# A change to a kernel

A Trainium2 kernel in raw Bass. Each change is traced through the code before it is run; then its result is given, and at the end why.

## The inputs

From the reference program:

~~~python
D_MODEL = 1024
BATCH = 1
SEQ = 1024
DEPTH = 1
DEC_BATCH = 8
DEC_SEQ = 8
PAST_LEN = 2048
PAGE_SIZE = 128
MIX_A = 512
A_GROUPS = 4
A_GW = MIX_A // A_GROUPS
CHUNK = 128
N_HEADS = 8
N_KV = 2
HEAD_DIM = 64
GQA = N_HEADS // N_KV
MIX_B = N_HEADS * HEAD_DIM
WINDOW = 128
IN_COLS = 2 * MIX_A + (N_HEADS + 2 * N_KV) * HEAD_DIM
REL_BUCKETS = 32
REL_MAX_EXACT = REL_BUCKETS // 2
REL_MAX_DIST = 128
N_MEM = 256
MEM_HEADS = 4
MEM_HEAD_DIM = 128
MEM_INNER = MEM_HEADS * MEM_HEAD_DIM
PEER_HEADS = 8
PEER_KEYS = 128
PEER_N = PEER_KEYS * PEER_KEYS
PEER_HALF = 128
PEER_QDIM = 2 * PEER_HALF
PEER_TOPK = 16
PEER_BLOCK = 128
EPS = 1e-6
kernel_name = 'hymba_gmlp_swa_peer_step'
~~~

The reference program's inputs, by name, type and shape:

~~~text
x_prompt: float32 [1, 1024, 1024]
x_sample: float32 [8, 8, 1024]
mem_prompt: float32 [1, 256, 1024]
cache_swa_k: float32 [1, 8, 128, 2, 64]
cache_swa_v: float32 [1, 8, 128, 2, 64]
cache_mem_k: float32 [1, 8, 256, 4, 128]
cache_mem_v: float32 [1, 8, 256, 4, 128]
norm_mix_g: float32 [1, 1024]
w_in: float32 [1, 1024, 1792]
ln_v_g: float32 [1, 512]
ln_v_b: float32 [1, 512]
spatial_w: float32 [1, 4, 128, 128]
spatial_b: float32 [1, 4, 128]
attn_sinks: float32 [1, 8]
rel_bias: float32 [32, 8]
norm_a_out_g: float32 [1, 512]
norm_b_out_g: float32 [1, 512]
w_out: float32 [1, 1024, 1024]
norm_mem_g: float32 [1, 1024]
norm_memsrc_g: float32 [1, 1024]
w_mq: float32 [1, 1024, 512]
w_mk: float32 [1, 1024, 512]
w_mv: float32 [1, 1024, 512]
w_mo: float32 [1, 512, 1024]
norm_ffn_g: float32 [1, 1024]
peer_wq: float32 [1, 1024, 2048]
peer_keys: float32 [1, 8, 2, 128, 128]
peer_u: float32 [1, 16384, 1024]
peer_v: float32 [1, 16384, 1024]
norm_final_g: float32 [1024]
~~~

## The kernel

This version passes the check below. Parts that the changes do not touch are left out, as marked.

~~~python
import numpy as np
import concourse.bass as bass
from concourse import mybir
from concourse.alu_op_type import AluOpType as ALU
F32 = mybir.dt.float32
F32R = mybir.dt.float32r
U32 = mybir.dt.uint32
ACT = mybir.ActivationFunctionType
AX = mybir.AxisListType
D = 1024
DC = D // 128
SEQ, DEC_B, DEC_L = 1024, 8, 8
SAMPLE = DEC_B * DEC_L
T = SEQ + SAMPLE
NT = SEQ // 128
# ... lines 16 to 21 left out
WIN = 128
SKEYS = WIN + DEC_L
NMEM, MH, MD = 256, 4, 128
MW = MH * MD
PH, PK, TOPK = 8, 128, 16
HK = PH * TOPK
NEG = -1e30
GONE = -3.0e38
# ... lines 30 to 60 stand in the diff
                      wsT, wsS, sbias, sbiasS, rel, sinks, w_mq, w_mk, w_mv, w_mo, wq, keysT, u_t, v_w,
                      consts, y, swa_kp, swa_vp, mem_k, mem_v, swa_ks, swa_vs, chunk_v):
    toep_d = nc.dram_tensor("toeplitz_rows", [NH, TOEP], F32).ap()
# ... lines 64 to 70 stand in the diff
    def sb(name, shape, dt=F32):
        size = int(np.prod(shape[1:])) * 4
        at = (cursor[0] + 31) // 32 * 32
        cursor[0] = at + size
        assert cursor[0] <= end, (name, cursor[0] - end)
        return nc.alloc_sbuf_tensor_at(name, shape, dt, offset=at)
# ... lines 77 to 119 left out
    cursor[0] = ab
# ... lines 121 to 130 left out
    cursor[0] = ab
# ... lines 132 to 138 left out
    cursor[0] = next_w
# ... lines 140 to 146 left out
    cursor[0] = at_wmq
# ... lines 148 to 150 left out
    cursor[0] = at_wmk + 4 * MW * 4
    qM = sb("qM", [128, MH, DEC_B * (SAMPLE + DEC_L)])
    assert cursor[0] <= at_mkTc
    cursor[0] = at_mkTc
    PTM = sb("PTM", [128, MH, 2, DEC_B * (SAMPLE + DEC_L)])
    xf = wmk[:, 0:2, :].rearrange("p a (b t) -> p (a b) t", t=128)
    xnc = wmk[:, 2:4, :].rearrange("p a b -> p (a b)")
    cursor[0] = common
    gs = sb("gs", [128, 2, PK, 4 * HALF])
    oneA = sb("oneA", [128, 2, 4, 128], F32R)
    plain = sb("plain", [128, 2, 4, 128])
    oneB = sb("oneB", [128, 2, 4, 2, 128], F32R)
    after_g = cursor[0]
    cursor[0] = common
# ... lines 165 to 176 stand in the diff
    cursor[0] = at_sel
    selT = sb("selT", [128, 3, TD])
# ... lines 179 to 185 left out
    sel = sb("sel", [128, 2, 3, HK])
    gsum = sb("gsum", [128, 2, PH])
    after_small = cursor[0]
# ... lines 189 to 203 stand in the diff
    vr = sb("vr", [128, 2, D])
    act_in = sb("act_in", [128, 2, TD])
    gate_in = sb("gate_in", [128, 2, TD])
    vh0 = sb("vh0", [128, QUAD, D], F32R)
    vl0 = sb("vl0", [128, QUAD, D], F32R)
# ... lines 209 to 235 stand in the diff
        return own_acc[:, t, :] if t < PICKY else acc[:, slot(t), :]
    cursor[0] = common
    yo = sb("yo", [128, 2, D])
    ysq = sb("ysq", [128, D])
    ps = nc.alloc_psum_tensor("ps", [128, 8, 512], F32)
# ... lines 241 to 243 left out
    def sem(name):
        if name not in sems:
            sems[name] = nc.alloc_semaphore(name)
        return sems[name]
    def need(e, name, value):
        if not (isinstance(value, int) and value <= 0):
            e.wait_ge(sem(name), value)
# ... lines 251 to 256 stand in the diff
    def need_again(e, name, value):
        first, had = AGAIN[name]
        e.wait_ge(sem(first), had + value)
# ... lines 260 to 278 left out
    class Drained:
# ... lines 280 to 283 left out
        def mark(self, ins):
# ... lines 285 to 290 stand in the diff
        if name not in SEEN:
            SEEN.append(name)
    def wide(ap, n):
        return ap.unsqueeze(len(ap.shape)).to_broadcast([*ap.shape, n])
    CONSTS_IN = 16 * 3
    def known(t, v):
        return isinstance(t, int) and t == v
    LAST = NT
    def pe_transposes(src, dst, p, done):
        for dc in range(DC):
            i = nc.tensor.transpose(dst[:, dc * 128:dc * 128 + p], src[0:p, dc * 128:(dc + 1) * 128],
                                    ident[0:p, 0:p])
        i.then_inc(sem(done), 1)
    def mm_sum(out, pairs, done=None):
        for k, (lhsT, rhs) in enumerate(pairs):
            i = nc.tensor.matmul(out, lhsT, rhs, start=(k == 0), stop=(k == len(pairs) - 1))
        if done:
            i.then_inc(sem(done), 1)
# ... lines 309 to 316 left out
    def last_projected(m):
        half_, dc = m // DC, m % DC
# ... lines 319 to 322 left out
    def a_pe(e, t, n):
# ... lines 324 to 327 left out
        last = isinstance(t, int) and t == LAST
        first = isinstance(t, int) and t == 0
# ... lines 330 to 427 left out
                e.wait_ge(sem("s_in"), 16)
# ... lines 429 to 478 left out
    def a_act(e, t, n):
        p = width(t)
        if t is not None:
            sample = isinstance(t, int) and t == LAST
            first = isinstance(t, int) and t == 0
            lo, hi = (WIN, 2 * WIN) if first else (0, SKEYS if sample else 2 * WIN)
# ... lines 485 to 541 left out
                e.wait_ge(sem("tokens_ws_in"), 16 * 4)
# ... lines 543 to 578 left out
    def a_dve(e, ch, t, n):
        p = width(t)
        sample = isinstance(t, int) and t == LAST
        first = isinstance(t, int) and t == 0
# ... lines 583 to 594 left out
        if t is not None:
            lo, hi = (WIN, 2 * WIN) if first else (0, SKEYS if sample else 2 * WIN)
# ... lines 597 to 734 left out
        e.wait_ge(sem("tokens_ws_in"), 16 * 4)
# ... lines 736 to 766 left out
            e.wait_ge(sem("m_w_in"), 16 * 2)
# ... lines 768 to 811 left out
    ORD = [0, NT] + list(range(1, NT))
# ... lines 813 to 859 left out
                e.wait_ge(sem("s_in"), 32)
# ... lines 861 to 912 left out
    def b_square(e, m):
        if m <= NT:
# ... lines 915 to 918 left out
            nc.scalar.activation(sq[0:mp, :], xres[0:mp, ORD[m], :], ACT.Square, accum_out=ssq[0:mp, 0:1]).then_inc(sem("b_xssq"), 1)
    def x_square_of(e, c):
# ... lines 921 to 923 left out
        e.drain()
# ... lines 925 to 931 stand in the diff
        if t == NT:
            split_high(e, 0)
# ... lines 934 to 936 left out
        if t is not None:
# ... lines 938 to 940 left out
            if ORD[t] == NT:
                e.wait_ge(sem("s_zero"), 2)
                nc.scalar.activation(own(PTM[:, 2:4, :, :].rearrange("p a b c -> p (a b) c")), own_ps(7), ACT.Copy).then_inc(sem("b_ptA"), 1)
# ... lines 944 to 987 left out
    def x_scaled(e, c):
# ... lines 989 to 991 left out
        nc.vector.tensor_scalar(xnc[0:p, :], xres[0:p, ORD[c], :], rst[0:p, 8:9], None, ALU.mult).then_inc(sem("c_xn"), 1)
    def x_gained(e, c, bank):
# ... lines 994 to 996 left out
        for k in range(2):
            i = nc.vector.tensor_tensor(xf[:, 4 * k:4 * k + 4, 0:p],
                                        ps[:, bank + k, :].rearrange("p (c t) -> p c t", t=128)[:, :, 0:p],
                                        wide(gain[:, 4, 4 * k:4 * k + 4], p), ALU.mult)
        i.then_inc(sem("c_xf"), 1)
# ... lines 1002 to 1008 stand in the diff
            x_gained(e, c, 0)
# ... lines 1010 to 1045 left out
        if t is not None:
            for k in range(2):
                c_ = slice(k * 512, k * 512 + 512)
                e.wait_ge(sem("b_out"), t * 2 + k + 1)
                nc.vector.tensor_tensor(xres[0:p, ORD[t], c_], xres[0:p, ORD[t], c_], ps[0:p, 6 + k, :], ALU.add).then_inc(sem("b_xmid"), 1)
# ... lines 1051 to 1054 left out
    def cols(t):
        return slice(t * 128, t * 128 + width(t))
# ... lines 1057 to 1086 stand in the diff
            n = 3 * c + ch
# ... lines 1088 to 1092 left out
    def picks_transposed(e, t, par):
        p = width(t)
        e.wait_ge(sem("c_sel"), t - PICKY + 1)
        e.wait_ge(sem("keys_sb"), 3 * NQB)
        e.wait_ge(sem("c_selT_turn"), t - PICKY + 1)
# ... lines 1098 to 1146 stand in the diff
    def kept(n):
        s = n % HALF * 4
        return gs[:, n // HALF % 2, :, s:s + 4]
    def gates_high(e, n):
        hf = n // HALF
        e.wait_ge(sem("c_g"), n + 1)
        if n % HALF == 0 and hf >= 2:
            e.wait_ge(sem(f"gates_out_{hf % 2}"), hf // 2 * 16)
        nc.scalar.activation(kept(n), quad_gates(n, 0), ACT.Copy).then_inc(sem("c_ghi"), 1)
    def operand_high(e, n):
        e.wait_ge(sem("c_plain"), n + 1)
        need(e, "c_g", n - 1)
        for k in range(4):
            tok = slice(4 * n + k, 4 * n + k + 1)
            i = nc.scalar.activation(oneB[:, n % 2, k, 0, :], plain[:, n % 2, k, :], ACT.Copy, scale=gh[:, tok].bitcast(F32))
        i.then_inc(sem("c_high"), 1)
    def picks_kept(e, t):
        p = width(t)
        e.wait_ge(sem("c_selt"), t - PICKY + 1)
        nc.scalar.activation(selT[:, :, dense_cols(t)], ps[:, 6, 0:384].rearrange("p (a b) -> p a b", a=3)[:, :, 0:p],
                             ACT.Copy).then_inc(sem("c_selT"), 1)
        e.wait_ge(sem("c_selT"), t - PICKY + 1)
        e.sem_inc(sem("c_selT_turn"), 1)
    def operand_next(e, n):
        if n + 2 < QUADS:
# ... lines 1172 to 1202 stand in the diff
            if PICKY + 1 <= t <= NT and j == PICK - 1:
                picks_kept(e, t - 1)
            if g == PICKED:
                picks_kept(e, NT)
                nc.scalar.activation(gh[:], selT[:, 2, :], ACT.Copy).then_inc(sem("gh_ready"), 1)
# ... lines 1208 to 1223 stand in the diff
        ch.wait()
# ... lines 1225 to 1236 left out
    def picks(e, ch, t, between):
# ... lines 1238 to 1251 left out
        nc.vector.tensor_tensor(g2, top[0:p, :, :], top[0:p, :, 0:1].to_broadcast([p, PH, TOPK]), ALU.subtract).then_inc(sem("c_cen"), 1)
# ... lines 1253 to 1263 left out
        if t < PICKY:
# ... lines 1265 to 1272 stand in the diff
        p = width(t)
# ... lines 1274 to 1277 left out
        ch(nc.vector.tensor_tensor(g2, g2, wide(gsum[0:p, 1, :], TOPK), ALU.mult))
# ... lines 1279 to 1285 stand in the diff
            if q < 2:
# ... lines 1287 to 1290 left out
        e.wait_ge(sem("keys_sb"), 3 * NQB)
# ... lines 1292 to 1296 left out
        e.wait_ge(sem("c_selT"), DT)
# ... lines 1298 to 1300 left out
        def operands(n):
            need(e, "c_g", n - 1)
# ... lines 1303 to 1335 stand in the diff
            else:
# ... lines 1337 to 1359 stand in the diff
        e.wait_ge(sem(f"v_in_{b % 2}"), (b // 2 + 1) * 16)
# ... lines 1361 to 1367 stand in the diff
        e.wait_ge(sem("gated"), b + 1)
        nc.scalar.activation(wboth(par, j)[:, 0:TD], act_in[:, b % 2, :], ACT.Copy).then_inc(sem("w_hi"), 1)
    def o_act(e):
        for b in range(QUAD, PK):
            expert_high(e, b)
        for i, t in enumerate(Y_ORDER):
# ... lines 1374 to 1448 stand in the diff
        if i == 0:
            need_again(e, "final_gain_in", 16)
        e.wait_ge(sem("y_rstd"), i + 1)
        if i >= 2:
            e.wait_ge(sem(f"y_out_{i % 2}"), i // 2 * 16)
# ... lines 1454 to 1491 stand in the diff
        def _(pool):
# ... lines 1493 to 1518 left out
            split_low(pool, 0)
# ... lines 1520 to 1526 stand in the diff
            a_act(act, None, None)
# ... lines 1528 to 1577 left out
        def _(sp):
            def load(dst, src, name):
                sp.dma_start(dst, src).then_inc(again(name), 16)
# ... lines 1581 to 1624 left out
            sp.wait_ge(sem("a_xmid"), (NT + 1) * 2)
            sp.wait_ge(sem("m_xn"), 2)
# ... lines 1627 to 1629 left out
            sp.wait_ge(sem("m_kv"), 4)
            load(mem_k.rearrange("(m p) c -> p m c", p=128), mkv[:, :, 0, :], "mem_out")
            load(mem_v.rearrange("(m p) c -> p m c", p=128), mkv[:, :, 1, :], "mem_out")
            def block_in(g):
                if g >= 2:
                    sp.wait_ge(sem("u_lo"), g - 1)
# ... lines 1636 to 1642 stand in the diff
                if t == NT:
# ... lines 1644 to 1650 stand in the diff
                    halves = QUADS // HALF
# ... lines 1652 to 1668 stand in the diff
                return hid_own.rearrange("(b a t) o -> b a (t o)", a=128, t=SP_T)[b]
            for g in range(NB):
                if g + 2 < NB:
                    block_in(g + 2)
                if g == NB - 1:
# ... lines 1674 to 1693 stand in the diff
                sp.wait_ge(sem("y_scaled"), i + 1)
                load(y[t * 128:t * 128 + width(t), :], yo[0:width(t), i % 2, :], f"y_out_{i % 2}")
            sp.wait_ge(sem("y_out_0"), (NT // 2 + 1) * 16)
            sp.wait_ge(sem("y_out_1"), NT // 2 * 16)
            for name in SEEN:
                sp.wait_ge(sem(name), 3 * (NT + 1))
# ... lines 1700 to 1723 left out
def laid_out(inp):
# ... lines 1725 to 1736 left out
    return dict(
# ... lines 1738 to 1750 left out
        u_t=l0["peer_u"].reshape(PK, PK, DC, 128).transpose(3, 1, 2, 0).reshape(128, PK, D),
# ... lines 1752 to 1769 left out
~~~

## The check

Each version is built for the chip and then run in the instruction-level simulator with its race detector on. The run must end, and the outputs must be finite and agree with the reference within bounds. A version can fail by a data race, a semaphore race, a deadlock, NaN or inf, wrong values, a read of memory that it has not written, or a refusal by the build. The simulator fills memory that was never written with NaN and refuses most reads of bytes that still belong to an earlier tile.

## Change 1, to the kernel above

~~~diff
--- before.py
+++ after.py
@@ -30,31 +30,61 @@
 EPS = 1e-6
 BUCKETS = 32
 TOEP = 384
-TG = [(0, 364), (364, 364), (728, 360)]
-NG = len(TG)
-NQB = 2 * PH
-NB = NQB + PK
-SELECT0 = NQB + 2
-PICK = 5
-PICKED = SELECT0 + PICK * (NT + 1)
-GATE0 = PICKED + 2
-PICKY = 2
+PICKY = 4
 SP_T = 128 * PICKY
 DSEQ, TD = SEQ - SP_T, T - SP_T
 DT = NT + 1 - PICKY
+OWN_CHUNKS = [(0, SP_T)]
+DENSE_CHUNKS = [(SP_T, TD // 2), (SP_T + TD // 2, TD // 2)]
+NG = len(OWN_CHUNKS) + len(DENSE_CHUNKS)
+NQB = 2 * PH
+OWN0, DENSE0 = NQB, NQB + PK
+NB = DENSE0 + PK
+SELECT0 = NQB + 2
+PICK = 11
+EXP_AT = 8
+PICKED = SELECT0 + PICK * (NT + 1)
+GATE0 = PICKED + 3
 QUADS = TD // 4
-ROWS = 4
-FIRST_ROWS = 6
-GATE1 = GATE0 + QUADS // 4
+QUADS_EACH = 2
+GATE1 = GATE0 + QUADS // QUADS_EACH
 HALF = 16
 QUAD = 4
-TURN = GATE1 + 3
+TURN = GATE1 + 8
+EARLY = [TURN, TURN + 1, TURN + 10, TURN + 11]
 NQUAD = PK // QUAD
-OGRP = 2 * DT
-O_BANKS = 7
-LAST_BANKS = 6
+ACTS = 32
+ROW_LAG = 4
+OWN_READY = DENSE0 + 4
+FIRST_ROWS = OWN_READY + 12
+KEPT_BANKS = 6
+OUT = [(NT, 0, None), (4, 0, 0), (4, 1, 1), (NT, 1, None), (5, 0, 2), (7, 0, None), (5, 1, 3), (6, 0, 4), (7, 1, None), (6, 1, 5)]
+OGRP = len(OUT)
+EACH = [k for k in range(OGRP) if OUT[k][2] is None]
 C_ID, C_FLIP, C_TRIL, C_BD, C_IOTA, C_OH, C_MASK, C_ROW = 0, 128, 256, 384, 448, 576, 960, 1344
 C_W = C_ROW + SAMPLE
+def chunks(g):
+    return OWN_CHUNKS + DENSE_CHUNKS if g < OWN0 else OWN_CHUNKS if g < DENSE0 else DENSE_CHUNKS
+def first(g):
+    return min(g, OWN0) * NG + max(0, min(g, DENSE0) - OWN0) * len(OWN_CHUNKS) + max(0, g - DENSE0) * len(DENSE_CHUNKS)
+def quads_of(g):
+    return [n for n in range((g - GATE0) * QUADS_EACH, (g - GATE0 + 1) * QUADS_EACH) if 0 <= n < QUADS]
+def rows_due(g):
+    if g < FIRST_ROWS:
+        return 0
+    early = min(g, GATE1 + 6) - FIRST_ROWS + 1
+    late = max(0, min(g, NB - 4) - GATE1 - 6)
+    return early + late * 5 // 2
+ROWS1 = rows_due(NB)
+def rows_due_out(qd, k):
+    return min(PICKY * HK, ROWS1 + (qd * OGRP + k + 1) * (PICKY * HK - ROWS1) // ((NQUAD - 2) * OGRP))
+ROWS0 = GATE1 + 7 - FIRST_ROWS
+ROW_SLOT = [i % 4 if i < ROWS0 else i % 8 if i < ROWS1 else i % 8 + (4 if i % 8 >= 4 else 0) for i in range(PICKY * HK)]
+ROW_LANE = [k if k < 4 else 4 + k % 4 for k in ROW_SLOT]
+def lane_count(i):
+    return sum(1 for j in range(i + 1) if ROW_LANE[j] == ROW_LANE[i])
+def slot_before(i):
+    return max([j for j in range(i) if ROW_LANE[j] == ROW_LANE[i]], default=-1)
 def width(t):
     return SAMPLE if isinstance(t, int) and t == NT else 128
 def hymba_step_kernel(nc, x, mem, kTc, vc, mkTc, mvc, swa_k_old, swa_v_old, gains, rows, final, w_in, w_out,
@@ -64,7 +94,7 @@
     x3_d = nc.dram_tensor("x_before_peer", [T, D], F32).ap()
     hid_d = nc.dram_tensor("hidden_after_gelu", [PK, 128, TD], F32).ap()
     hid_own = nc.dram_tensor("hidden_of_own_tokens", [PK * 128 * SP_T, 1], F32).ap()
-    gates_d = nc.dram_tensor("gates", [QUADS // HALF, 128, PK, 4 * HALF], F32).ap()
+    gates_d = nc.dram_tensor("gates", [PK, 128, TD], F32).ap()
     base0 = nc.sbuf_base
     end = nc.sbuf_usable_end
     cursor = [base0]
@@ -165,12 +195,17 @@
     skey = sb("skey", [128, NT + 2, 2 * PH, PK])
     assert cursor[0] <= after_g
     cursor[0] = after_g
-    xh = sb("xh", [128, DC, T], F32R)
-    xl = sb("xl", [128, DC, T], F32R)
+    xoh = sb("xoh", [128, DC, SP_T], F32R)
+    at_xol = cursor[0]
+    xol = sb("xol", [128, DC, SP_T], F32R)
+    at_xd = cursor[0]
+    xdh = sb("xdh", [128, DC, TD], F32R)
+    xdl = sb("xdl", [128, DC, TD], F32R)
     after_x = cursor[0]
     ur = sb("ur", [128, 2, D])
     uh = sb("uh", [128, 2, D], F32R)
     ul = sb("ul", [128, 2, D], F32R)
+    at_hid = cursor[0]
     hid = sb("hid", [128, 2, T])
     at_sel = cursor[0]
     kys = sb("kys", [128, 2 * PH, PK])
@@ -189,15 +224,15 @@
     cursor[0] = at_v16
     gh = sb("gh", [128, TD], F32R)
     assert cursor[0] <= after_small
-    cursor[0] = base0 + 31
+    cursor[0] = after_small
+    picked = sb("picked", [128, PICKY, HK])
+    where = sb("where", [128, PICKY, 2, HK], U32)
+    assert cursor[0] <= end
     cst_at = (base0 + 31) // 32 * 32
     cursor[0] = cst_at + 4 * C_OH
-    picked = sb("picked", [128, PICKY, 3, HK])
+    own_act = sb("own_act", [128, PICKY, HK])
     assert cursor[0] <= cst_at + 4 * C_ROW
-    cursor[0] = cst_at + 4 * C_OH
-    where = sb("where", [128, PICKY, 3, HK], U32)
     cursor[0] = cst_at + 4 * C_FLIP
-    own_act = sb("own_act", [128, PICKY, HK])
     own_row = sb("own_row", [128, 8])
     assert cursor[0] <= cst_at + 4 * C_IOTA
     cursor[0] = common
@@ -209,27 +244,36 @@
     w0a = sb("w0a", [128, 2, 2 * TD], F32R)
     fgain = sb("fgain", [128, D])
     stack = sb("stack", [128, SAMPLE])
+    at_rows_b = cursor[0]
+    rows_b = sb("rows_b", [128, 4, D])
+    assert cursor[0] <= after_g
+    cursor[0] = at_rows_b
+    vl1 = sb("vl1", [128, QUAD, D], F32R)
+    cursor[0] = after_g
+    rows_a = sb("rows_a", [128, 4, D])
+    assert cursor[0] <= at_xol
+    cursor[0] = at_xol
     own_acc = sb("own_acc", [128, PICKY, D])
-    assert cursor[0] <= after_g
-    cursor[0] = after_g
+    assert cursor[0] <= at_xd
+    cursor[0] = at_xd
     vh1 = sb("vh1", [128, QUAD, D], F32R)
-    vl1 = sb("vl1", [128, QUAD, D], F32R)
     w1 = sb("w1", [128, QUAD, 2 * TD], F32R)
-    rows_a = sb("rows_a", [128, ROWS // 2, D])
     assert cursor[0] <= after_x
     cursor[0] = after_x
     acc = sb("acc", [128, DT, D])
-    rows_b = sb("rows_b", [128, ROWS // 2, D])
-    assert cursor[0] >= at_sel
+    rows_c = sb("rows_c", [128, 3, D])
+    assert at_hid <= cursor[0] <= at_sel
+    cursor[0] = at_sel
     w0b = sb("w0b", [128, 2, 2 * TD], F32R)
-    assert cursor[0] <= end
+    row_d = sb("row_d", [128, D])
+    assert cursor[0] <= after_small
     vh, vl = (vh0, vh1), (vl0, vl1)
     def wboth(par, j):
         return w1[:, j, :] if par else (w0a, w0b)[j // 2][:, j % 2, :]
     def row_slot(i):
-        return (rows_a, rows_b)[i % ROWS // 2][:, i % 2, :]
-    O_ORDER = [NT] + list(range(PICKY, NT))
-    Y_ORDER = [0, 1, 2, 3, NT, 4, 5, 6, 7]
+        part, k = divmod(ROW_SLOT[i], 4)
+        return rows_a[:, k, :] if part == 0 else rows_b[:, k, :] if part == 1 else rows_c[:, k, :] if k < 3 else row_d[:, :]
+    Y_ORDER = [0, 1, 2, 3, 4, 5, 7, 6, NT]
     def slot(t):
         return 0 if t == NT else t - PICKY + 1
     def whole(t):
@@ -251,6 +295,7 @@
     AGAIN = {
         "mem_in_0": ("const_in", 48), "mem_in_1": ("w_in_0", 16), "v_new_out": ("toep_moved", 32), "s_vnew": ("rows_in", 64),
         "keys_in": ("s_k_in", 32), "final_gain_in": ("w_out_in", 32), "own_acc_in": ("x_in_0", 16),
+        "acc_in_0": ("m_w_in", 32), "acc_in_1": ("s_in", 32), "mem_out": ("w_in_1", 16), "x3_out": ("tokens_ws_in", 64),
     }
     def again(name):
         return sem(AGAIN[name][0] if name in AGAIN else name)
@@ -285,6 +330,10 @@
             pass
         def wait(self):
             self.e.drain()
+    def high_of(t):
+        return xoh[:, :, t * 128:t * 128 + 128] if t < PICKY else xdh[:, :, t * 128 - SP_T:t * 128 - SP_T + width(t)]
+    def low_of(t):
+        return xol[:, :, t * 128:t * 128 + 128] if t < PICKY else xdl[:, :, t * 128 - SP_T:t * 128 - SP_T + width(t)]
     SEEN = []
     def seen(e, name):
         e.sem_inc(sem(name), 1)
@@ -925,7 +974,7 @@
         nc.scalar.activation(sq[0:p, :], xres[0:p, ORD[c], :], ACT.Square, accum_out=ssq[0:p, 8:9]).then_inc(sem("c_xssq"), 1)
     def x_high(e, c):
         e.wait_ge(sem("c_xf"), c + 1)
-        nc.scalar.activation(xh[:, :, cols(ORD[c])], xf[:, :, 0:width(ORD[c])], ACT.Copy).then_inc(sem("xh_ready"), 1)
+        nc.scalar.activation(high_of(ORD[c]), xf[:, :, 0:width(ORD[c])], ACT.Copy).then_inc(sem("xh_ready"), 1)
     def b_act(e, t, q, x, c):
         if t is not None and t >= 1:
             x_square_of(e, t - 1)
@@ -1002,7 +1051,7 @@
     def x_low(e, c):
         p = width(ORD[c])
         e.wait_ge(sem("xh_ready"), c + 1)
-        nc.vector.tensor_tensor(xl[:, :, cols(ORD[c])], xf[:, :, 0:p], xh[:, :, cols(ORD[c])].bitcast(F32),
+        nc.vector.tensor_tensor(low_of(ORD[c]), xf[:, :, 0:p], high_of(ORD[c]).bitcast(F32),
                                 ALU.subtract).then_inc(sem("xl_ready"), 1)
     def b_dve(e, ch, t, q, x, c):
         if c is not None:
@@ -1057,30 +1106,33 @@
     def dense_cols(t):
         return slice((t - PICKY) * 128, (t - PICKY) * 128 + width(t))
     def h_bank(g, k):
-        return (g * NG + k) % 4
-    def hidden_block(e, g, like, quads=None):
-        par = like % 2
+        return (first(g) + k) % 4
+    def hidden_block(e, g):
+        par = g % 2
+        quads = quads_of(g)
         e.wait_ge(sem("u_hi"), g + 1)
         e.wait_ge(sem("u_lo"), g + 1)
-        for k, (o, w) in enumerate(TG):
-            need(e, "gelu", g * NG + k - 3)
-            if known(g, 0):
+        steps = len(chunks(g)) * 3 * DC
+        for k, (o, w) in enumerate(chunks(g)):
+            need(e, "gelu", first(g) + k - 3)
+            if g == 0:
                 if k == 0:
                     e.wait_ge(sem("c_xf"), NT)
                 if k == 1:
                     x_transposes(e, NT, 6)
                 e.wait_ge(sem("xl_ready"), max(ORD.index(t) for t in range(o // 128, (o + w + 127) // 128)) + 1)
+            hi, lo, o = (xoh, xol, o) if o < SP_T else (xdh, xdl, o - SP_T)
             parts = [(a[:, par, dc * 128:(dc + 1) * 128], b[:, dc, o:o + w])
-                     for dc in range(DC) for a, b in ((uh, xh), (uh, xl), (ul, xh))]
+                     for dc in range(DC) for a, b in ((uh, hi), (uh, lo), (ul, hi))]
             for m, (lhsT, rhs) in enumerate(parts):
-                i = nc.tensor.matmul(ps[:, h_bank(like, k), 0:w], lhsT, rhs, start=(m == 0), stop=(m == len(parts) - 1))
+                i = nc.tensor.matmul(ps[:, h_bank(g, k), 0:w], lhsT, rhs, start=(m == 0), stop=(m == len(parts) - 1))
                 if m == len(parts) - 1:
                     i.then_inc(sem("hidden"), 1)
-                if quads is not None and (k * len(parts) + m) % 18 == 17:
-                    q = (k * len(parts) + m) // 18
-                    gate_quad(e, quads + q, q)
+                done = k * len(parts) + m + 1
+                if quads and done % (steps // QUADS_EACH) == 0:
+                    gate_quad(e, quads[done // (steps // QUADS_EACH) - 1])
     def key_scores(e, c):
-        e.wait_ge(sem("gelu"), (c + 1) * NG)
+        e.wait_ge(sem("gelu"), first(c + 1))
         if c == 0:
             need_again(e, "keys_in", 16)
         for ch in range(3):
@@ -1098,49 +1150,32 @@
         for k in range(3):
             i = nc.tensor.transpose(ps[:, 6, k * 128:k * 128 + p], sel[0:p, par, k, :], ident[0:p, 0:p])
         i.then_inc(sem("c_selt"), 1)
-    def gate_quad(e, n, q):
+    def gate_quad(e, n):
+        q = n % 2
         e.wait_ge(sem("c_high"), n + 1)
         e.wait_ge(sem("c_low"), n + 1)
-        if isinstance(n, int) and n < 2:
+        e.wait_ge(sem("c_one"), n + 1)
+        if n < 2:
             e.wait_ge(sem("c_selT"), DT)
         else:
             e.wait_ge(sem("c_free"), n - 1)
         for k in range(4):
-            i = nc.tensor.matmul(ps[:, 4 + 2 * (q % 2) + k // 2, (k % 2) * 256:(k % 2) * 256 + 256], oneA[:, q % 2, k, :],
-                                 oneB[:, q % 2, k, :, :].rearrange("p a b -> p (a b)"), start=True, stop=True)
+            i = nc.tensor.matmul(ps[:, 4 + 2 * q + k // 2, (k % 2) * 256:(k % 2) * 256 + 256], oneA[:, q, k, :],
+                                 oneB[:, q, k, :, :].rearrange("p a b -> p (a b)"), start=True, stop=True)
         i.then_inc(sem("c_g"), 1)
     def h_pe(e):
-        for g in range(SELECT0):
-            hidden_block(e, g, g)
+        for g in range(NB):
+            hidden_block(e, g)
             if 0 < g <= NQB:
                 key_scores(e, g - 1)
-        def picking(t, like):
-            for j in range(PICK):
-                hidden_block(e, SELECT0 + t * PICK + j, SELECT0 + like * PICK + j)
-            if like >= PICKY + 1:
-                picks_transposed(e, t - 1, (like - 1) % 2)
-        for t in range(PICKY + 1):
-            picking(t, t)
-        with e.Fori(PICKY + 1, NT - 1, 4) as t:
-            for k in range(4):
-                picking(t + k, PICKY + 1 + k)
-        for t in range(NT - 1, NT + 1):
-            picking(t, t)
-        hidden_block(e, PICKED, PICKED)
-        picks_transposed(e, NT, NT % 2)
-        hidden_block(e, PICKED + 1, PICKED + 1)
-        def gating(t, blocks):
-            for j in range(blocks):
-                hidden_block(e, GATE0 + t * 8 + j, GATE0 + j, t * 32 + j * 4)
-        gating(0, 8)
-        with e.Fori(1, QUADS // 32) as t:
-            gating(t, 8)
-        gating(QUADS // 32, QUADS % 32 // 4)
-        for g in range(GATE1, NB):
-            hidden_block(e, g, g)
+            t, j = divmod(g - SELECT0, PICK)
+            if PICKY + 1 <= t <= NT and j == PICK - 1:
+                picks_transposed(e, t - 1, (t - 1) % 2)
+            if g == PICKED:
+                picks_transposed(e, NT, NT % 2)
     def split_high(e, g):
         e.wait_ge(sem(f"u_in_{g % 2}"), (g // 2 + 1) * 16)
-        need(e, "hidden", (g - 1) * NG)
+        need(e, "hidden", first(g - 1) if g >= 2 else 0)
         nc.scalar.activation(uh[:, g % 2, :], ur[:, g % 2, :], ACT.Copy).then_inc(sem("u_hi"), 1)
     def quad_gates(n, part):
         return ps[:, 4 + 2 * (n % 2):6 + 2 * (n % 2), :].rearrange("p b (t s j) -> p s j (b t)", t=2, s=2)[:, part, :, :]
@@ -1172,31 +1207,38 @@
             operand_high(e, n + 2)
     def gates_out(e, hf):
         e.wait_ge(sem("c_free"), (hf + 1) * HALF)
-        e.dma_start(gates_d[hf], gs[:, hf % 2, :, :]).then_inc(sem(f"gates_out_{hf % 2}"), 16)
+        e.dma_start(gates_d[:, :, hf * 4 * HALF:(hf + 1) * 4 * HALF].rearrange("b p t -> p b t"),
+                    gs[:, hf % 2, :, :]).then_inc(sem(f"gates_out_{hf % 2}"), 16)
     def h_act(e):
         e.sem_inc(sem("c_selT_turn"), 1)
         for g in range(NB):
-            for k, (o, w) in enumerate(TG):
-                e.wait_ge(sem("hidden"), g * NG + k + 1)
+            quads = quads_of(g)
+            for k, (o, w) in enumerate(chunks(g)):
                 if k == 0 and g >= 2:
                     if g - 2 < NQB:
                         e.wait_ge(sem("keys_mm"), (g - 1) * 3)
                     else:
-                        e.wait_ge(sem(f"hid_out_{g % 2}"), (g - NQB) // 2 * 32)
-                if GATE0 <= g < GATE1:
-                    gates_high(e, (g - GATE0) * 4 + k)
-                    operand_next(e, (g - GATE0) * 4 + k)
+                        e.wait_ge(sem(f"hid_out_{g % 2}"), (g - NQB) // 2 * 16)
+                last = k == len(chunks(g)) - 1
+                if quads and last and g < DENSE0:
+                    gates_high(e, quads[0])
+                    operand_next(e, quads[0])
+                e.wait_ge(sem("hidden"), first(g) + k + 1)
+                if last and g + 2 < NB:
+                    split_high(e, g + 2)
                 nc.scalar.activation(hid[:, g % 2, o:o + w], ps[:, h_bank(g, k), 0:w],
                                      ACT.Copy if g < NQB else ACT.Gelu_apprx_tanh).then_inc(sem("gelu"), 1)
-                if k == 0 and GATE0 + 4 <= g <= GATE1 and (g - GATE0) % 4 == 0:
-                    gates_out(e, (g - GATE0) // 4 - 1)
-            if g + 2 < NB:
-                split_high(e, g + 2)
-            if GATE0 <= g < GATE1:
-                gates_high(e, (g - GATE0) * 4 + 3)
-                operand_next(e, (g - GATE0) * 4 + 3)
+                if quads and k == 0 and g >= DENSE0:
+                    gates_high(e, quads[0])
+                    operand_next(e, quads[0])
+            for n in quads[1:]:
+                gates_high(e, n)
+                operand_next(e, n)
+            for n in quads_of(g - 1):
+                if n % HALF == HALF - 1:
+                    gates_out(e, n // HALF)
             t, j = divmod(g - SELECT0, PICK)
-            if 0 <= t <= NT and j == 3:
+            if 0 <= t <= NT and j == EXP_AT:
                 p = width(t)
                 e.wait_ge(sem("c_cen"), t + 1)
                 nc.scalar.activation(sel_of(t, 2), sel_of(t, 2), ACT.Exp).then_inc(sem("c_exp"), 1)
@@ -1208,16 +1250,45 @@
             if g == PICKED + 1:
                 operand_high(e, 0)
                 operand_high(e, 1)
-            if TURN < g <= TURN + QUAD:
-                expert_high(e, g - TURN - 1)
+            if g - 4 in EARLY:
+                expert_high(e, EARLY.index(g - 4))
     def split_low(e, g):
         e.wait_ge(sem("u_hi"), g + 1)
         nc.gpsimd.tensor_tensor(ul[:, g % 2, :], ur[:, g % 2, :], uh[:, g % 2, :].bitcast(F32), ALU.subtract).then_inc(sem("u_lo"), 1)
+    def dense_split_low(e, g):
+        e.wait_ge(sem("u_hi"), g + 1)
+        e.wait_ge(sem("u_lo"), g)
+        nc.vector.tensor_tensor(ul[:, g % 2, :], ur[:, g % 2, :], uh[:, g % 2, :].bitcast(F32), ALU.subtract).then_inc(sem("u_lo"), 1)
+    def operand_low(e, n):
+        e.wait_ge(sem("c_plain"), n + 1)
+        nc.gpsimd.tensor_tensor(oneB[:, n % 2, :, 1, :], plain[:, n % 2, :, :], wide(selT[:, 2, 4 * n:4 * n + 4], 128),
+                                ALU.mult).then_inc(sem("c_low"), 1)
     def h_pool(e):
-        for g in range(2, NB):
-            split_low(e, g)
+        rows = 0
+        for g in range(GATE1):
+            if g == GATE0 - 1:
+                operand_low(e, 0)
+                operand_low(e, 1)
+            for n in quads_of(g):
+                if n + 2 < QUADS:
+                    operand_low(e, n + 2)
+            if g + 2 < DENSE0:
+                split_low(e, g + 2)
+            if g == OWN_READY:
+                e.wait_ge(sem("own_places"), PICKY)
+                for k in range(2):
+                    e.wait_ge(sem(f"hid_out_{k}"), PK // 2 * 16)
+            if OWN_READY <= g:
+                for i in range(3 * (g - OWN_READY), 3 * (g - OWN_READY) + 3):
+                    if i < ACTS:
+                        act_fetched(e, i)
+            while rows < rows_due(g + 2):
+                picked_fetched(e, rows)
+                rows += 1
+        for i in range(rows, PICKY * HK):
+            picked_fetched(e, i)
     def sel_of(t, k):
-        return picked[:, t, k, :] if t < PICKY else sel[0:width(t), t % 2, k, :]
+        return picked[:, t, :] if t < PICKY and k == 2 else sel[0:width(t), t % 2, k, :]
     def top16(ch, out16, idx16, vals, cnt):
         for k in range(cnt):
             nc.vector.max(out16[:, k, 0:8], vals[:, k, :])
@@ -1265,8 +1336,8 @@
             own_places(ch, t)
     def own_places(ch, t):
         block_first = i16f[:, :, :].rearrange("p a b -> p (a b)")
-        ch(nc.vector.scalar_tensor_tensor(block_first, picked[:, t, 1, :], float(PK), picked[:, t, 0, :], op0=ALU.mult, op1=ALU.add))
-        ch(nc.vector.scalar_tensor_tensor(where[:, t, 0, :], picked[:, t, 0, :], float(PK), picked[:, t, 1, :], op0=ALU.mult, op1=ALU.add))
+        ch(nc.vector.scalar_tensor_tensor(block_first, sel_of(t, 1), float(PK), sel_of(t, 0), op0=ALU.mult, op1=ALU.add))
+        ch(nc.vector.scalar_tensor_tensor(where[:, t, 0, :], sel_of(t, 0), float(PK), sel_of(t, 1), op0=ALU.mult, op1=ALU.add))
         ch(nc.vector.tensor_scalar(where[:, t, 1, :], block_first, float(SP_T), own_row[:, 0:1], ALU.mult, ALU.add))
         nc.vector.sem_inc(sem("own_places"), 1)
     def softmaxed(e, ch, t):
@@ -1279,7 +1350,7 @@
         if t >= PICKY:
             e.sem_inc(sem("c_sel"), 1)
     def h_dve(e, ch):
-        e.wait_ge(sem("x3_out"), (NT + 1) * 16)
+        need_again(e, "x3_out", (NT + 1) * 16)
         for n in range(3 * NQB):
             c, q = divmod(n, 3)
             e.wait_ge(sem("keys_mm"), n + 1)
@@ -1303,33 +1374,49 @@
             tok = slice(4 * n, 4 * n + 4)
             if n >= 2:
                 e.wait_ge(sem("c_high"), n - 1)
+                e.wait_ge(sem("c_low"), n - 1)
             nc.vector.tensor_tensor(plain[:, n % 2, :, :], iota.unsqueeze(1).to_broadcast([128, 4, 128]),
                                     wide(selT[:, 1, tok], 128), ALU.is_equal).then_inc(sem("c_plain"), 1)
             nc.vector.tensor_tensor(oneA[:, n % 2, :, :], iota.unsqueeze(1).to_broadcast([128, 4, 128]),
-                                    wide(selT[:, 0, tok], 128), ALU.is_equal)
-            e.wait_ge(sem("c_plain"), n + 1)
-            nc.vector.tensor_tensor(oneB[:, n % 2, :, 1, :], plain[:, n % 2, :, :], wide(selT[:, 2, tok], 128),
-                                    ALU.mult).then_inc(sem("c_low"), 1)
+                                    wide(selT[:, 0, tok], 128), ALU.is_equal).then_inc(sem("c_one"), 1)
         def gates_low(n):
             e.wait_ge(sem("c_ghi"), n + 1)
             nc.vector.tensor_tensor(kept(n), kept(n), quad_gates(n, 1), ALU.add).then_inc(sem("c_free"), 1)
         operands(0)
         operands(1)
-        for n in range(QUADS):
-            if n + 2 < QUADS:
-                operands(n + 2)
-            gates_low(n)
-    def output_quad(e, qd, par):
+        rows = 0
+        for g in range(GATE0, NB):
+            quads = quads_of(g)
+            for n in quads:
+                if n + 2 < QUADS:
+                    operands(n + 2)
+                if n == quads[-1] and DENSE0 <= g + 2 < NB:
+                    dense_split_low(e, g + 2)
+                gates_low(n)
+            if not quads and g + 2 < NB:
+                dense_split_low(e, g + 2)
+            if g - 2 in EARLY:
+                expert_gated(e, EARLY.index(g - 2))
+            if g - 6 in EARLY:
+                expert_low(e, EARLY.index(g - 6))
+            while rows < rows_due(g):
+                row_added(e, rows)
+                rows += 1
+    def output_quad(e, qd):
+        par = qd % 2
         e.wait_ge(sem("v_lo"), (qd + 1) * QUAD)
         e.wait_ge(sem("w_lo"), (qd + 1) * QUAD)
-        for k in range(OGRP):
-            t, h = O_ORDER[k // 2], k % 2
-            ring = LAST_BANKS if known(qd, NQUAD - 1) else O_BANKS
-            if known(qd, 0) and k < O_BANKS:
-                if k == 0:
-                    e.wait_ge(sem("gelu"), NB * NG)
+        if qd == 0:
+            e.wait_ge(sem("gelu"), first(NB))
+            e.wait_ge(sem("c_free"), QUADS)
+        for k, (t, h, bank) in enumerate(OUT):
+            if bank is None:
+                n = qd * len(EACH) + EACH.index(k)
+                need(e, "added", n - 1)
+                bank = KEPT_BANKS + n % 2
+                opens, closes = True, True
             else:
-                e.wait_ge(sem("added"), qd * OGRP + k - (ring if k >= ring else O_BANKS) + 1)
+                opens, closes = qd == 0, qd == NQUAD - 1
             c = slice(h * 512, (h + 1) * 512)
             if t == NT:
                 parts = [(wboth(par, b)[:, DSEQ:DSEQ + 2 * SAMPLE], v_[par][:, b, c]) for b in range(QUAD) for v_ in (vh, vl)]
@@ -1337,23 +1424,19 @@
                 high, low = (t - PICKY) * 128, TD + SAMPLE + (t - PICKY) * 128
                 parts = [(wboth(par, b)[:, o:o + 128], v_[par][:, b, c])
                          for b in range(QUAD) for o, v_ in ((high, vh), (low, vh), (high, vl))]
-            mm_sum(ps[:, k % ring, :], parts, "output")
-            if known(qd, NQUAD - 1) and k == 5:
-                sample_summed(e)
+            for m, (lhsT, rhs) in enumerate(parts):
+                i = nc.tensor.matmul(ps[:, bank, :], lhsT, rhs, start=(opens and m == 0), stop=(closes and m == len(parts) - 1))
+            i.then_inc(sem("output"), 1)
     def sample_summed(e):
-        e.wait_ge(sem("added"), (NQUAD - 1) * OGRP + 2)
+        e.wait_ge(sem("added"), (NQUAD - 1) * len(EACH) + EACH[-1] + 1)
         e.wait_ge(sem("stacked"), 1)
         for h in range(2):
-            i = nc.tensor.matmul(ps[0:SAMPLE, 6 + h, :], stack[:, :], acc[:, slot(NT), h * 512:(h + 1) * 512], start=True, stop=True)
+            i = nc.tensor.matmul(ps[0:SAMPLE, KEPT_BANKS + h, :], stack[:, :], acc[:, slot(NT), h * 512:(h + 1) * 512], start=True, stop=True)
         i.then_inc(sem("s_sum"), 1)
     def o_pe(e):
-        output_quad(e, 0, 0)
-        output_quad(e, 1, 1)
-        with e.Fori(2, NQUAD - 2, 2) as qd:
-            output_quad(e, qd, 0)
-            output_quad(e, qd + 1, 1)
-        output_quad(e, NQUAD - 2, 0)
-        output_quad(e, NQUAD - 1, 1)
+        for qd in range(NQUAD):
+            output_quad(e, qd)
+        sample_summed(e)
     def expert_high(e, b):
         qd, j = divmod(b, QUAD)
         par = qd % 2
@@ -1361,7 +1444,7 @@
         if b == 0:
             e.wait_ge(sem("c_g"), QUADS)
         if qd == 1 and j == 0:
-            e.wait_ge(sem("hidden"), NB * NG)
+            e.wait_ge(sem("hidden"), first(NB))
         if qd >= 2:
             e.wait_ge(sem("output"), (qd - 1) * OGRP)
         nc.scalar.activation(vh[par][:, j, :], vr[:, b % 2, :], ACT.Copy).then_inc(sem("v_hi"), 1)
@@ -1374,75 +1457,82 @@
             p = width(t)
             if t == NT:
                 e.wait_ge(sem("s_whole"), 2)
+            elif t < PICKY:
+                e.wait_ge(sem("row_used"), (t + 1) * HK)
             else:
-                if t < PICKY:
-                    e.wait_ge(sem("row_used"), (t + 1) * HK)
-                else:
-                    e.wait_ge(sem("added"), (NQUAD - 1) * OGRP + 2 * (t - PICKY) + 4)
+                e.wait_ge(sem("added"), (NQUAD - 1) * len(EACH) + max(k for k in range(OGRP) if OUT[k][0] == t) + 1)
             need(e, "y_rstd", i)
             if i == 0:
                 e.wait_ge(sem("w_lo"), PK)
             nc.scalar.activation(ysq[0:p, :], whole(t)[0:p, :], ACT.Square, accum_out=ssq[0:p, 0:1]).then_inc(sem("y_ssq"), 1)
-    def act_fetched(e, t, c):
+    def act_fetched(e, i):
+        t, c = divmod(i, HK)
+        part = i // ACTS
+        need(e, "row_used", (part - 2) * ACTS + 1 if part >= 2 else 0)
         e.indirect_dma_start(own_act[:, t, c:c + 1], None, hid_own, bass.IndirectOffsetOnAxis(ap=where[:, t, 1, c:c + 1], axis=0),
-                             element_offset=t * 128).then_inc(sem(f"own_act_in_{t}"), 16)
+                             element_offset=t * 128).then_inc(sem(f"own_act_in_{part % 2}"), 16)
     def row_fetched(e, i):
         t, c = divmod(i, HK)
-        need(e, "row_used", i - ROWS + 1)
+        need(e, "row_used", slot_before(i) + 1)
+        if i == ROWS0:
+            for k in range(2):
+                e.wait_ge(sem(f"gates_out_{k}"), (QUADS // HALF + 1 - k) // 2 * 16)
+        if i == ROWS1:
+            e.wait_ge(sem("hidden"), first(NB))
+            for k in range(2):
+                e.wait_ge(sem(f"hid_out_{k}"), PK * 16)
         e.indirect_dma_start(row_slot(i), None, v_w.rearrange("a b d -> (a b) d"),
-                             bass.IndirectOffsetOnAxis(ap=where[:, t, 0, c:c + 1], axis=0)).then_inc(sem(f"row_in_{i % ROWS}"), 16)
-    def rows_pool(e):
-        e.wait_ge(sem("own_places"), PICKY)
-        for k in range(2):
-            e.wait_ge(sem(f"hid_out_{k}"), PK // 2 * 32)
-        for i in range(ROWS):
-            row_fetched(e, i)
-        for c in range(HK):
-            act_fetched(e, 0, c)
-        for i in range(ROWS, PICKY * HK):
-            row_fetched(e, i)
-            if i - ROWS < HK:
-                act_fetched(e, 1, i - ROWS)
+                             bass.IndirectOffsetOnAxis(ap=where[:, t, 0, c:c + 1], axis=0)).then_inc(sem(f"row_in_{ROW_LANE[i]}"), 16)
+    def picked_fetched(e, i):
+        row_fetched(e, i)
+        if i + ACTS < PICKY * HK:
+            act_fetched(e, i + ACTS)
     def o_pool(e, ch):
         for i, t in enumerate(Y_ORDER):
             p = width(t)
             e.wait_ge(sem("y_ssq"), i + 1)
             need(e, "y_scaled", i)
             rsqrt_mean(ch, ssq[0:p, 0:1], rst[0:p, 0:1], 1.0 / D, p, 0, 1).then_inc(sem("y_rstd"), 1)
-    def expert(e, b):
-        qd, j = divmod(b, QUAD)
-        par = qd % 2
+    def expert_gated(e, b):
         e.wait_ge(sem(f"act_in_{b % 2}"), (b // 2 + 1) * 16)
         e.wait_ge(sem(f"gate_in_{b % 2}"), (b // 2 + 1) * 16)
         nc.vector.tensor_tensor(act_in[:, b % 2, :], act_in[:, b % 2, :], gate_in[:, b % 2, :], ALU.mult).then_inc(sem("gated"), 1)
+    def expert_low(e, b):
+        qd, j = divmod(b, QUAD)
+        par = qd % 2
         e.wait_ge(sem("v_hi"), b + 1)
         nc.vector.tensor_tensor(vl[par][:, j, :], vr[:, b % 2, :], vh[par][:, j, :].bitcast(F32), ALU.subtract).then_inc(sem("v_lo"), 1)
         e.wait_ge(sem("w_hi"), b + 1)
         w = wboth(par, j)
         nc.vector.tensor_tensor(w[:, TD:TD + SAMPLE], act_in[:, b % 2, DSEQ:TD], w[:, DSEQ:TD].bitcast(F32), ALU.subtract)
         nc.vector.tensor_tensor(w[:, TD + SAMPLE:2 * TD], act_in[:, b % 2, 0:DSEQ], w[:, 0:DSEQ].bitcast(F32), ALU.subtract).then_inc(sem("w_lo"), 1)
+    def expert(e, b):
+        expert_gated(e, b)
+        expert_low(e, b)
     def summed(e, qd, k):
-        t, h = O_ORDER[k // 2], k % 2
+        t, h, bank = OUT[k]
         c = slice(h * 512, h * 512 + 512)
+        if bank is None:
+            bank = KEPT_BANKS + (qd * len(EACH) + EACH.index(k)) % 2
         e.wait_ge(sem("output"), qd * OGRP + k + 1)
-        if qd == 0 and k in (0, 4, 12):
-            part = (0, 4, 12).index(k)
-            e.wait_ge(sem(f"acc_in_{part}"), 32 if part == 0 else 16)
-        nc.vector.tensor_tensor(acc[:, slot(t), c], acc[:, slot(t), c], ps[:, k % (LAST_BANKS if qd == NQUAD - 1 else O_BANKS), :], ALU.add).then_inc(sem("added"), 1)
+        if qd == 0 and k == EACH[0]:
+            need_again(e, "acc_in_0", 32)
+        if qd == 0 and k == EACH[2]:
+            need_again(e, "acc_in_1", 16)
+        nc.vector.tensor_tensor(acc[:, slot(t), c], acc[:, slot(t), c], ps[:, bank, :], ALU.add).then_inc(sem("added"), 1)
     def row_added(e, i):
         t, c = divmod(i, HK)
-        if c == 0:
-            if t == 0:
-                need_again(e, "own_acc_in", 16)
-            e.wait_ge(sem(f"own_act_in_{t}"), 16 * HK)
-            nc.vector.tensor_tensor(own_act[:, t, :], own_act[:, t, :], picked[:, t, 2, :], ALU.mult)
+        if i == 0:
+            need_again(e, "own_acc_in", 16)
+        if i % ACTS == 0:
+            part = i // ACTS
+            e.wait_ge(sem(f"own_act_in_{part % 2}"), (part // 2 + 1) * ACTS * 16)
+            nc.vector.tensor_tensor(own_act[:, t, c:c + ACTS], own_act[:, t, c:c + ACTS], picked[:, t, c:c + ACTS], ALU.mult)
             e.drain()
-        e.wait_ge(sem(f"row_in_{i % ROWS}"), (i // ROWS + 1) * 16)
+        e.wait_ge(sem(f"row_in_{ROW_LANE[i]}"), lane_count(i) * 16)
         need(e, "row_used", i)
         nc.vector.scalar_tensor_tensor(own_acc[:, t, :], row_slot(i), own_act[:, t, c:c + 1], own_acc[:, t, :],
                                        op0=ALU.mult, op1=ALU.add).then_inc(sem("row_used"), 1)
-    def rows_due(qd, k):
-        return min(PICKY * HK, max(0, (qd - FIRST_ROWS) * OGRP + k + 1) * PICKY * HK // ((NQUAD - 2 - FIRST_ROWS) * OGRP))
     def scaled_out(e, i):
         t = Y_ORDER[i]
         p = width(t)
@@ -1454,38 +1544,29 @@
         nc.vector.scalar_tensor_tensor(yo[0:p, i % 2, :], whole(t)[0:p, :], rst[0:p, 0:1], fgain[0:p, :],
                                        op0=ALU.mult, op1=ALU.mult).then_inc(sem("y_scaled"), 1)
     def o_dve(e):
-        e.wait_ge(sem("c_g"), QUADS)
-        for b in range(QUAD):
-            expert(e, b)
         e.wait_ge(sem("u_lo"), NB)
         nc.vector.memset(acc[SAMPLE:128, slot(NT), :], 0.0)
         nc.vector.tensor_tensor(stack[:, :], ident[:, 0:SAMPLE], ident[:, SAMPLE:128], ALU.add).then_inc(sem("stacked"), 1)
         e.wait_ge(sem("stacked"), 1)
-        cuts = (0, 3, 7, 10, OGRP)
-        rows = 0
+        rows = ROWS1
         for qd in range(NQUAD - 1):
-            for j in range(QUAD):
-                if qd > 0:
-                    expert(e, (qd + 1) * QUAD + j)
-                for k in range(cuts[j], cuts[j + 1]):
+            for k in range(OGRP):
+                if k in (0, 2, 4, 7):
+                    expert(e, (qd + 1) * QUAD + (0, 2, 4, 7).index(k))
+                if k in EACH:
                     summed(e, qd, k)
-                    while rows < rows_due(qd, k):
-                        row_added(e, rows)
-                        rows += 1
-                if qd == 0:
-                    expert(e, QUAD + j)
-        for k in range(2):
+                while rows < rows_due_out(qd, k):
+                    row_added(e, rows)
+                    rows += 1
+        for k in range(OGRP):
             summed(e, NQUAD - 1, k)
-        for i, t in enumerate(Y_ORDER):
-            if t == NT:
-                e.wait_ge(sem("s_sum"), 1)
-                for h in range(2):
-                    nc.vector.tensor_copy(acc[0:SAMPLE, slot(NT), h * 512:(h + 1) * 512], ps[0:SAMPLE, 6 + h, :]).then_inc(sem("s_whole"), 1)
-            else:
-                for h in range(2 if t >= PICKY else 0):
-                    summed(e, NQUAD - 1, 2 * (t - PICKY) + 2 + h)
-            if i >= 1:
-                scaled_out(e, i - 1)
+            if k % 2 == 1 and k // 2 < PICKY:
+                scaled_out(e, k // 2)
+        for i in range(PICKY, NT):
+            scaled_out(e, i)
+        e.wait_ge(sem("s_sum"), 1)
+        for h in range(2):
+            nc.vector.tensor_copy(acc[0:SAMPLE, slot(NT), h * 512:(h + 1) * 512], ps[0:SAMPLE, KEPT_BANKS + h, :]).then_inc(sem("s_whole"), 1)
         scaled_out(e, NT)
     with nc.Block() as block:
         @block.gpsimd
@@ -1520,7 +1601,6 @@
             x_pool(pool, ch, NT)
             split_low(pool, 1)
             h_pool(pool)
-            rows_pool(pool)
             o_pool(pool, ch)
         @block.scalar
         def _(act):
@@ -1636,7 +1716,7 @@
                 if g < NQB:
                     load(ur[:, g % 2, :].rearrange("p (c k) -> p c k", c=DC), wq[:, :, g * 128:(g + 1) * 128], f"u_in_{g % 2}")
                 else:
-                    load(ur[:, g % 2, :], u_t[:, g - NQB, :], f"u_in_{g % 2}")
+                    load(ur[:, g % 2, :], u_t[:, (g - NQB) % PK, :], f"u_in_{g % 2}")
             for i, t in enumerate(ORD):
                 sp.wait_ge(sem("b_xmid"), (i + 1) * 2)
                 load(x3_d[t * 128:t * 128 + width(t), :], xres[0:width(t), t, :], "x3_out")
@@ -1644,7 +1724,7 @@
                     sp.wait_ge(sem("b_pv"), i + 1)
                     block_in(0)
                     block_in(1)
-            sp.wait_ge(sem("mem_out"), 32)
+            need_again(sp, "mem_out", 32)
             load(kys[:], keysT, "keys_in")
             def expert_in(b):
                 if b == 0:
@@ -1652,17 +1732,17 @@
                     sp.wait_ge(sem("c_g"), QUADS)
                     sp.wait_ge(sem("gates_out_0"), (halves + 1) // 2 * 16)
                     sp.wait_ge(sem("gates_out_1"), halves // 2 * 16)
+                    for k in range(2):
+                        sp.wait_ge(sem(f"hid_out_{k}"), (PK + QUAD) // 2 * 16)
                 if b >= 2:
                     sp.wait_ge(sem("v_lo"), b - 1)
                 load(vr[:, b % 2, :], v_w[:, b, :], f"v_in_{b % 2}")
-                if b < 2:
-                    sp.wait_ge(sem(f"hid_out_{b}"), 32)
-                else:
+                if b >= 2:
                     sp.wait_ge(sem("w_lo"), b - 1)
                 load(act_in[:, b % 2, :], hid_d[b], f"act_in_{b % 2}")
                 if b >= 2:
                     sp.wait_ge(sem("gated"), b - 1)
-                load(gate_in[:, b % 2, :].rearrange("p (h t) -> p h t", t=4 * HALF), gates_d[:, :, b, :].rearrange("h p t -> p h t"), f"gate_in_{b % 2}")
+                load(gate_in[:, b % 2, :], gates_d[b], f"gate_in_{b % 2}")
             def acc_in(t, n, part):
                 load(acc[:, slot(t):slot(t) + n, :], x3_d[t * 128:(t + n) * 128, :].rearrange("(t p) d -> p t d", p=128), f"acc_in_{part}")
             def own_hidden(b):
@@ -1674,20 +1754,22 @@
                     sp.wait_ge(sem("u_lo"), NB)
                     load(acc[0:SAMPLE, slot(NT), :], x3_d[SEQ:T, :], "acc_in_0")
                     acc_in(PICKY, 1, 0)
-                if g >= NQB:
-                    sp.wait_ge(sem("gelu"), (g + 1) * NG)
-                    load(hid_d[g - NQB], hid[:, g % 2, SP_T:T], f"hid_out_{g % 2}")
-                    load(own_hidden(g - NQB), hid[:, g % 2, 0:SP_T], f"hid_out_{g % 2}")
-                if TURN <= g < TURN + QUAD:
-                    expert_in(g - TURN)
-                if g == TURN:
+                if g >= OWN0:
+                    sp.wait_ge(sem("gelu"), first(g + 1))
+                    if g < DENSE0:
+                        load(own_hidden(g - OWN0), hid[:, g % 2, 0:SP_T], f"hid_out_{g % 2}")
+                    else:
+                        load(hid_d[g - DENSE0], hid[:, g % 2, SP_T:T], f"hid_out_{g % 2}")
+                if g == DENSE0 + 2:
+                    sp.wait_ge(sem("hidden"), first(DENSE0))
                     load(own_acc[:], x3_d[0:SP_T, :].rearrange("(t p) d -> p t d", p=128), "own_acc_in")
-            sp.wait_ge(sem("hidden"), NB * NG)
-            acc_in(PICKY + 1, 4, 1)
+                if g in EARLY:
+                    expert_in(EARLY.index(g))
+            sp.wait_ge(sem("hidden"), first(NB))
+            acc_in(PICKY + 1, NT - PICKY - 1, 1)
             load(fgain[:], final.partition_broadcast(128), "final_gain_in")
             for k in range(2):
-                sp.wait_ge(sem(f"hid_out_{k}"), PK // 2 * 32)
-            acc_in(PICKY + 5, NT - PICKY - 5, 2)
+                sp.wait_ge(sem(f"hid_out_{k}"), PK * 16)
             for b in range(QUAD, PK):
                 expert_in(b)
             for i, t in enumerate(Y_ORDER):
~~~

### Trace

1. The diff, in order.
- Constants: PICKY=4, SP_T=512, TD=576, DT=5, DENSE0=144, NB=272, SELECT0=18, PICKED=117, GATE0=120, GATE1=192, OUT of ten entries, row lanes.
- DRAM and SBUF: `gates_d` relaid; `xoh/xol/xdh/xdl`; `picked`, `where`, `own_act`, `own_row` moved; `rows_a/b/c`, `row_d`, `vl1`, `w0b` re-aliased.
- AGAIN: four more shared semaphores.
- PE: blocks split into own and dense, two quads per block, no loops.
- ACT, DVE, Pool: quads reordered, `c_low` to Pool, dense `u_lo` to DVE, rows fetched and added during the hidden phase.
- Output: banks 0..5 kept over all quads, four chunks summed each quad in banks 6 and 7; reordered tail.
- SP: dense and own hidden written separately, early experts, fewer `acc` parts.

2. Aliases in bytes. From `common`, `vr` 8192, `act_in` and `gate_in` 4608 each, `vh0` and `vl0` 16384 each, `w0a` 9216, `fgain` 4096, `stack` 256: `rows_b` spans 63744..80128. The gate buffers total 65536+4096+4096+8192=81920, so that assert holds. `rows_a` is exactly `xoh` (16384), `own_acc` exactly `xol`; `vh1` plus `w1` is 34816 of 36864. `acc` 20480 plus `rows_c` 12288 gives 32768, between `at_hid` 24576 and `at_sel` 33280. The size of the small area, and so the new `assert cursor[0] <= end`, depends on omitted lines.

3. May Pool fill `rows_a` while `xoh` is read? Pool at g=148 waits for both `hid_out` at `PK // 2 * 16`=1024. Each own output follows gelu, which follows the hidden matmul. ACT at g=144 itself waits `hid_out_0` at 1024, so increments of a later DMA cannot stand in. `xol` is replaced after `sp.wait_ge(sem("hidden"), first(DENSE0))`. Both are closed.

4. Does `rows_b` meet live gates? ROWS0=39. The Pool loop ends at g=191 with rows_due(193)=34, so row 39 comes afterwards and waits `gates_out_0` at 80, `gates_out_1` at 64. Nine halves give exactly five and four DMAs, and the last follows `c_free` 144, hence every quad. Row 214 starts `rows_c` and `row_d`, and waits for `hidden` first(NB) and `hid_out` 2048 each. Then `vl1` overwrites `rows_b` only after `v_hi` 5; DVE has itself consumed all rows below 214 by then.

5. Row lanes: row 4 waits `row_used` 1, row 39 (lane 7) has no predecessor, row 43 (lane 3) follows row 35, row 214 (lane 6) follows 206 and waits 207. `lane_count` matches one DMA per lane at a time. Activations: 32 are fetched by g=158 before row 0; part 2 waits `row_used` 1, after part 0 was consumed.

6. Is there a cycle around the quads? At g=120 PE needs operands 0 and 1, made after `gh_ready` at ACT g=117 and at Pool g=119. Quad 0 issues after 12 matmuls, quad 1 after 24. DVE `operands(2)` needs `c_g` 1, `c_high` 1, `c_low` 1; Pool and ACT then make operand 2. At g=144 the quads fall after each of the two chunks. DVE's `dense_split_low(e, g + 2)` waits for ACT's split of g+2, which needs block g complete; quad n1 was issued at its end using operands from g-1. At g=191 only quad 143 remains, and no new operand is required. No cycle appears. `oneB` overwrite by Pool inherits `c_g` through `c_plain`.

7. Does `u_lo` with two writers mix? Pool makes 0..143, DVE's first waits `u_lo` 144, so counts are ordered. Early experts: SP at 200 loads b=0, DVE gates at 202, ACT splits at 204, DVE lows at 206; SP at 210 needs `v_lo` 1. This order also runs.

8. Hidden PSUM banks: consecutive chunk numbers modulo 4, with gelu at number minus 3, protect each old bank. At block 0, chunks need tiles up to index of 3, of 6, then of 7; tile 7 is transposed at k=1 before the third chunk waits. Outputs wait for gelu first(NB) and `c_free` 144 before reusing banks 0..7. Kept banks open only at quad 0, one group per bank.

9. Shared semaphores: `acc_in_0` waits 64 on `m_w_in`, two loads; `acc_in_1` waits 48 on `s_in`, one load covering tiles 5..7. `x3_out` waits 208, nine loads. Whether earlier waiters on `tokens_ws_in`, `m_w_in` and `w_in_1` always pass first rests partly on omitted lines; printed waits belong to earlier phases.

10. Output rings. EACH=[0,3,5,8]. PE has `need(e, "added", n - 1)` and `bank = KEPT_BANKS + n % 2`. In quad 0, n=2 reuses bank 6 and needs one addition, that of n=0. In quad 15, n=62 needs 61, the addition of n=60. Those counts assume that every `added` is an EACH chunk.

11. Does that assumption survive quad 31? DVE there runs `for k in range(OGRP): summed(e, NQUAD - 1, k)`, including kept banks. Before it, `added` is 124. k=0 makes 125, k=1 makes 126, k=2 makes 127, k=3 makes 128. PE at k=3 is n=125, bank 7, requiring 124: correct. PE at k=5 is n=126, bank 6, requiring 125: k=0 was added, correct. PE at k=8 is n=127, bank 7, requiring only 126. That value is met by k=1, while bank 7 is read by k=3, whose addition makes 128.

12. Does another wait order that read? `output_quad` waits for `v_lo` and `w_lo` 128 at its start; DVE produced both during quad 30. Nothing else separates k=3 from k=8 on PE. DVE, after k=1, enters `scaled_out(e, 0)`, waiting for `y_rstd`, before k=2 and k=3. Thus PE may write bank 7 with start while DVE's read is pending. Four chunks of matmuls usually give DVE time, so values may well be right, but no semaphore expresses it. The Trainium skill's PSUM page names a TensorE write against a VectorE read of one bank and quadrant as a collision; semaphores must guard it.

13. Tail: `sample_summed` waits 124+8+1=133, matching all-chunk counting. ACT waits 127, 131, 133, 134 for tiles 4, 5, 7, 6, in order. DVE scales tiles 0..3 at k=1,3,5,7; all 512 rows are due by quad 29. No cycle. Y parity counts stay five and four.

14. Weighing: the bank 7 reuse in the last quad is a missing order on every schedule, though only a strict happens-before check need report it when timing is kind. The unseen space and shared semaphores rank lower. The forecast is a data race in PSUM bank 7 between PE k=8 and DVE's k=3 sum.

Verdict before the run: it fails with a data race (chance of passing: 39 in 100).

### Result

The version failed with a data race.

~~~text
PsumBankConflict: PSUM bank conflict (core 0): PE WRITE(ps) and the earlier DVE READ(ps) both use PSUM bank 7, partitions 0-31, and nothing orders them: the earlier instruction is DVE instruction #3504 and engine PE is only synchronized with DVE instructions through #3501.
Prior Instruction I-15801 : DVE TensorTensor wait:S[output]>=314 out=[dt.float32@acc_151_set+512:[[5120, 128], [1, 512]]] in=[dt.float32@acc_151_set+512:[[5120, 128], [1, 512]], dt.float32@ps_set+3584:[[4096, 128], [1, 512]]] op=AluOpType.add  update:S[added]++1
Current Instruction I-34033 :  PE Matmult wait:S[added]>=126 out=[dt.float32@ps_set+3584:[[4096, 128], [1, 512]]] in=[dt.float32r@vh1_149_set+512:[[4096, 128], [1, 512]], dt.float32r@w1_150_set+384:[[4608, 128], [1, 128]]] start_tensor_calc=True stop_tensor_calc=False tile_size=(128, 128) tile_position=(0, 0) 
~~~

## Trying a fix

Steps 11 and 12 found it: DVE #3504, waiting `output` 314 (k=3), reads bank 7; the PE write waiting `added` 126 is k=8. PE is ordered only through #3501. The wait must count quad 31's kept-bank additions: `added` 128.

~~~diff
--- before.py
+++ after.py
@@ -1413,5 +1413,6 @@
             if bank is None:
                 n = qd * len(EACH) + EACH.index(k)
-                need(e, "added", n - 1)
+                at = EACH.index(k)
+                need(e, "added", n - 1 if qd < NQUAD - 1 or at < 2 else (NQUAD - 1) * len(EACH) + EACH[at - 2] + 1)
                 bank = KEPT_BANKS + n % 2
                 opens, closes = True, True
~~~

In quad 31, k=5 still waits 125, the addition of k=0, and k=8 now waits 128, the addition of k=3 that reads bank 7. DVE reaches k=3 without needing k=8, so no cycle arises. `sample_summed` at 133 and the waits of ACT already count every chunk. What remains is the unseen tail: a later race there, or wrong values, could have been hidden by this stop. Chance of passing: 85 in 100.

The patched version passed the check.

The run confirms that counting the kept-bank additions of k=1 and k=2, so that k=8 waits for the addition of k=3, orders bank 7 in the last quad; the patched version was not run on a chip. The patch cures the fault. Quads 0 to 30 and k=0, 3 and 5 keep their old counts, so only k=8 waits longer, for the read it must follow. It gives up no permitted overlap.

## Why change 1 failed

A TensorE write into a PSUM bank must be ordered after VectorE's last read of that bank and quadrant; the Trainium skill's page "PSUM — Partial Sum Buffer" names the two together as `PSUM_COLLISION`. Before the change every chunk in every quad was summed and counted, so each wait named its own reader. A chip would be exposed whenever DVE runs late (not run): an early matmul would also overwrite an unread sum.

The trace in hindsight. The forecast was right, by the real cause, found in steps 10 to 12; the result confirms the pair, and the patched version passes.

Step 6 is false where it says "At g=191 only quad 143 remains": with GATE0=120 and two quads per block, `quads_of(191)` is [142, 143]. Its conclusion stands, since neither calls for a new operand.

Steps 2 and 9 rested partly on left-out lines. Step 12's "usually give DVE time" was a guess about timing; the checker objected to the missing order. The patched version passes with the space and shared semaphores unchanged, so those doubts are settled for this check only.

To carry over. When a change makes a semaphore count only some chunks in most loop trips but all of them in the last, recompute each bank-reuse wait in that last trip and name the chunk whose increment meets it.
